# A change to a kernel

A Trainium2 kernel in Tile for eight cores. Each change is traced through the code before it is run; then its result is given, and at the end why.

## The inputs

From the reference program:

~~~python
D_MODEL = 1024
BATCH = 1
SEQ = 512
DEPTH = 1
GRID_W = 64
CTX_LEN = 256
N_MOD = 6
EPS = 1e-6
NEG_INF = -1e30
D_MIX = D_MODEL
NA_HEAD_DIM = 64
D_NA = D_MIX // 2
NA_HEADS = D_NA // NA_HEAD_DIM
NA_WIN_H = 8
NA_WIN_W = 16
RPB_H = 2 * NA_WIN_H - 1
RPB_W = 2 * NA_WIN_W - 1
D_HY = D_MIX // 4
HY_ORDER = 2
HY_SHORT = 3
HY_EMB = 33
HY_FILT = 64
HY_FAST_DECAY = 0.3
HY_SLOW_DECAY = 1.5
HY_TARGET = 1e-2
D_CF = D_MIX - D_NA - D_HY
CF_KERNEL = 31
D_IN = 3 * D_NA + (HY_ORDER + 1) * D_HY + 2 * D_CF
N_EXPERTS = 16
EC_CAPACITY = 2
EXPERT_FF = 2 * D_MODEL
kernel_name = 'hybrid_na_hyena_conformer_ecmoe_dit'
~~~

## The kernel

This version passes the check below. Parts that the changes do not touch are left out, as marked.

~~~python
import math
import numpy as np
from concourse import mybir, bass
BF = mybir.dt.bfloat16
F16 = mybir.dt.float16
F32 = mybir.dt.float32
I32 = mybir.dt.int32
ALU = mybir.AluOpType
AF = mybir.ActivationFunctionType
# ... lines 10 to 16 stand in the diff
        "b_mod": (None, ALLC),
        "na_rpb": (None, ALLC, None, None),
        "expert_w1": (None, ALLC, None, None),
        "expert_w3": (None, ALLC, None, None),
        "expert_w2": (None, ALLC, None, None),
    }
def dbg(nc, name, ap):
    pass
def _consts():
    p = np.arange(128)
    c32 = np.zeros((128, 524), np.float32)
    c32[:, 0:128] = np.eye(128)
    c32[:, 128:256] = (p[:, None] % 64 == p[None, :] % 64)
    c32[:, 256:384] = (p[None, :] == (p[:, None] + 64) % 128)
    c32[:, 384:448] = np.arange(64)[None, :]
    f = np.arange(4)[None, :] * 128 + p[:, None]
    half = np.pi * (f + 0.5) / 1024.0
# ... lines 34 to 47 stand in the diff
    c16[:, 800:832] = 1.0 / 256.0
    c16[:, 832:960] = 1.0
    a = np.arange(512)
    ang = 2 * np.pi * (((2 * a[:, None] + 1) * (2 * a[None, :] + 1)) % 4096) / 4096.0
    cs = np.stack([np.cos(ang), np.sin(ang)]).reshape(2, 4, 128, 512).transpose(2, 0, 1, 3)
    cs = np.ascontiguousarray(cs).astype(np.float16)
    pos = np.arange(512, dtype=np.float32)[:, None]
    t = pos / np.float32(511)
    fb = np.linspace(1e-4, 15, 16, dtype=np.float32)[None, :]
    an = fb * np.float32(2.0 * math.pi) * pos / np.float32(512)
    zt = np.concatenate([t, np.cos(an), -np.sin(an)], axis=1).T.astype(np.float32)
    rate = np.abs(np.linspace(math.log(1e-2) / 1.5, math.log(1e-2) / 0.3, 256, dtype=np.float32))
    dec = np.exp(-t * rate[None, :]).astype(np.float32)
    dec2 = np.stack([dec, dec], 0)
    dec2[1, 0, :] = 0.0
    dec2 = dec2.reshape(2, 4, 128, 8, 32).transpose(3, 2, 1, 0, 4)
    return c32, c16, cs, np.ascontiguousarray(zt), np.ascontiguousarray(dec2).reshape(8 * 128, 256)
def kernel(tc, ins, outs):
    nc = tc.nc
    V, S, T, P, Q = nc.vector, nc.scalar, nc.tensor, nc.gpsimd, nc.sync
    h32, h16, hcs, hzt, hdec = _consts()
    d32 = nc.inline_tensor(h32, name="c32")
    d16 = nc.inline_tensor(h16, name="c16")
    dcs = nc.inline_tensor(hcs, name="cs16")
    dzt = nc.inline_tensor(hzt, name="zt32")
    ddec = nc.inline_tensor(hdec, name="dec32")
    pid = nc.sync.partition_id()
    pers = tc.alloc_tile_pool(name="pers", bufs=1)
    mem = tc.alloc_tile_pool(name="mem", bufs=1)
    psg = tc.alloc_tile_pool(name="psg", bufs=4, space=bass.MemoryType.PSUM)
    psb = tc.alloc_tile_pool(name="psb", bufs=2, space=bass.MemoryType.PSUM)
    K = 1024
    def gps(name):
        return psg.tile([128, 512], F32, name=name, tag="g")
    def gps16(name):
        return psg.tile([128, 1024], F16, name=name, tag="g")
    def ptile(shape, dt, name):
        return pers.tile(shape, dt, name=name)
    def at(kb, shape, dt, name):
        return mem.tile(shape, dt, name=name, offset=int(kb * K))
    def rsqrt(v, y, a, src, scale, eps, iters=2):
        V.tensor_scalar(v, src, scale, eps, op0=ALU.mult, op1=ALU.add)
        V.tensor_scalar(y.bitcast(I32), v.bitcast(I32), 1, None, op0=ALU.logical_shift_right)
        V.tensor_scalar(y.bitcast(I32), y.bitcast(I32), -1.0, 1597463007.0, op0=ALU.mult, op1=ALU.add)
        for _ in range(iters):
            V.tensor_tensor(a, y, y, op=ALU.mult)
            V.scalar_tensor_tensor(a, a, -0.5, v, op0=ALU.mult, op1=ALU.mult)
            V.scalar_tensor_tensor(y, a, 1.5, y, op0=ALU.add, op1=ALU.mult)
        return y
    def rsqrt1(v, y, a, src, scale, eps, iters=2):
        V.tensor_scalar(v, src, scale, eps, op0=ALU.mult, op1=ALU.add)
        V.tensor_scalar(y.bitcast(I32), v.bitcast(I32), 1, None, op0=ALU.logical_shift_right)
        V.tensor_scalar(y.bitcast(I32), y.bitcast(I32), -1.0, 1597463007.0, op0=ALU.mult, op1=ALU.add)
        for _ in range(iters):
            V.scalar_tensor_tensor(a, y, v, y, op0=ALU.mult, op1=ALU.mult)
            V.tensor_scalar(a, a, -0.5, 1.5, op0=ALU.mult, op1=ALU.add)
            V.tensor_tensor(y, a, y, op=ALU.mult)
        return y
    ct = ptile([128, 2, 8], BF, "ct")
    wmod = at(64, [128, 8, 768], BF, "wmod")
    xn = at(76, [128, 6, 1024], BF, "xn")
    win = at(116, [128, 8, 352], BF, "win")
    k16 = ptile([128, 1024], F16, "k16")
    k32 = ptile([128, 524], F32, "k32")
    bmod = ptile([128, 6], BF, "bmod")
    n1g = ptile([128, 8], BF, "n1g")
    n2g = ptile([128, 8], BF, "n2g")
    zt = at(92, [33, 512], F32, "zt")
    f1 = ptile([33, 64], BF, "f1")
    f2 = ptile([64, 64], BF, "f2")
    f3 = ptile([64, 4, 32], BF, "f3")
    fv = ptile([64, 3], BF, "fv")
    dec = at(94, [128, 4, 2, 32], F32, "dec")
    rpb = ptile([31, 15], BF, "rpb")
    hsw = ptile([97, 3, 3, 32], BF, "hsw")
    hyd = ptile([128, 2, 32], BF, "hyd")
    wb = ptile([128, 8, 32], BF, "wb")
    cfb = ptile([128, 1], BF, "cfb")
    lng = ptile([128, 2, 8], BF, "lng")
    dk = ptile([97, 3, 96], BF, "dk")
    csm = at(128, [128, 2, 4, 512], F16, "csm")
    rw = ptile([128, 8, 16], BF, "rw")
    wout = at(136, [128, 8, 1024], BF, "wout")
    xo = ptile([128, 512], BF, "xo")
# ... lines 132 to 142 stand in the diff
    V.memset(warm[:], 0.0)
    glu = at(166, [128, 544], F16, "glu")
    up = at(161, [97, 514], F16, "up")
    V.memset(glu[:], 0.0)
    V.memset(up[0:96, 0:1], 0.0)
    V.memset(up[0:96, 513:514], 0.0)
    V.memset(wb[96:128, 7, :], 0.0)
    P.memset(dk[96:97], 0.0)
    ones128 = ptile([128, 128], F32, "ones128")
    P.memset(ones128[:], 1.0)
# ... lines 153 to 200 stand in the diff
    perm = k32[:, 256:384]
    iota64 = k32[:, 384:448]
    cosw = k32[:, 448:452]
    sinw = k32[:, 452:456]
    tcol = k32[:, 456:460]
    wmask = k32[:, 460:524]
    toks = k16[:, 128:640]
    delta4 = k16[:, 768:800]
# ... lines 209 to 228 stand in the diff
    wo = ins["w_out"][0]
    Q.dma_start(out=wout[0:64], in_=wo[0:512, :].rearrange("(r p) d -> p r d", p=64))
    Q.dma_start(out=wout[64:96], in_=wo[512:768, :].rearrange("(r p) d -> p r d", p=32))
    Q.dma_start(out=wout[96:128], in_=wo[768:1024, :].rearrange("(r p) d -> p r d", p=32))
    w13load(8, 16)
    g1f = ptile([33, 64], F32, "g1f")
    g2f = ptile([64, 64], F32, "g2f")
    g3f = ptile([64, 128], F32, "g3f")
    gv = ptile([64, 3], F32, "gv")
# ... lines 238 to 244 stand in the diff
    csl = ptile([128, 8, 2], F16, "csl")
    V.tensor_scalar(csl[:].rearrange("p k c -> p c k"), cs2[:], 0.5, None, op0=ALU.mult)
# ... lines 247 to 262 stand in the diff
            T.matmul(pm[:, 2 * j:2 * j + 2], wmod[:, k, 128 * j:128 * j + 128], csl[:, k, :], start=(k == 0), stop=(k == 7))
    ml = ptile([128, 6, 2], F32, "ml")
    mall = ptile([128, 8, 12], F32, "mall")
    V.tensor_tensor(ml[:], pm[:, 0:12].rearrange("p (j c) -> p j c", c=2), bmod[:].unsqueeze(2).to_broadcast([128, 6, 2]), op=ALU.add)
    with tc.collective(replica_groups=GROUPS, shared_outs=[mall[:]], sems=1) as cc:
# ... lines 268 to 303 stand in the diff
    pvg = phv[:, 512:1024]
    def ptx(k):
        pt = gps("ptx")
        for t in range(4):
            T.matmul(pt[:, 128 * t:128 * t + 128], xn[:, t, 128 * k:128 * k + 128], dgs[:, t, :], start=True, stop=True)
        if k % 2 == 0:
            S.activation(xt[:, k, 0:512], pt[:], AF.Identity, bias=mod(0)[:, k:k + 1], scale=am[:, 0, k:k + 1])
        else:
            V.tensor_scalar(xt[:, k, 0:512], pt[:], am[:, 0, k:k + 1], mod(0)[:, k:k + 1], op0=ALU.mult, op1=ALU.add)
    def proj(k):
        T.matmul(pha, win[:, k, 0:128], xt[:, k, 0:512], start=(k == 0), stop=(k == 7))
        T.matmul(pvg[0:96, :], win[:, k, 256:352], xt[:, k, 0:512], start=(k == 0), stop=(k == 7))
    for k in range(4):
        ptx(k)
    for k in range(8):
# ... lines 319 to 328 stand in the diff
    cfbf = ptile([128, 1], F32, "cfbf")
# ... lines 330 to 335 stand in the diff
    S.copy(up[0:96, 1:513], pha[0:96, :])
    V.tensor_scalar(sg[cq], sg[cq], 0.5, 0.5, op0=ALU.mult, op1=ALU.add)
    V.tensor_tensor(glu[cq, 12:524], pha[cq, :], sg[cq], op=ALU.mult)
# ... lines 339 to 348 stand in the diff
            k = 2 * k2 + kh
            for t in range(2):
                T.matmul(pt[:, 256 * kh + 128 * t:256 * kh + 128 * t + 128], xn[:, 4 + t, 128 * k:128 * k + 128], dgs[:, 4 + t, :], start=True, stop=True)
        for kh in range(2):
            k = 2 * k2 + kh
            if k2 % 2 == 0:
# ... lines 355 to 390 stand in the diff
    fb = at(154, [128, 4, 2, 64], F32, "fb")
    V.tensor_tensor(fb[:].rearrange("p t d (o c) -> p (t d) o c", o=2),
                    pf3[:].rearrange("p (td o c) -> p td o c", td=8, o=2),
                    dec[:].rearrange("p t d c -> p (t d) c").unsqueeze(2).to_broadcast([128, 8, 2, 32]), op=ALU.mult)
    pvt = gps16("pvt")
    for t in range(6):
        T.transpose(pvt[:, 64 * t:64 * t + 64], vT[:, 128 * t:128 * t + 128], k16[0:64, 0:64])
    vn = at(173.5, [128, 6, 64], F16, "vn")
    S.copy(vn[:].rearrange("p t c -> p (t c)"), pvt[:, 0:384])
    dbg(nc, "qT", qT[:])
    dbg(nc, "kT", kT[:])
    dbg(nc, "vn", vn[:])
    g1b = at(164, [128, 512], F16, "g1b")
    pgbs = []
    for hh in range(2):
        pgb = gps("pgb")
        T.matmul(pgb[:], k16[:, 832:960], dg1[:, 4 * hh:4 * hh + 4, :].rearrange("p a b -> p (a b)"), start=True, stop=True)
        pgbs.append(pgb)
    for hh in range(2):
        S.copy(g1b[64 * hh:64 * hh + 64, :], pgbs[hh][64 * hh:64 * hh + 64, :])
    w13load(16, 32)
    pmf = at(156, [128, 2, 4, 64], F16, "pmf")
    P.tensor_tensor(pmf[:, 0], fb[:, :, 0, :], fb[:, :, 1, :], op=ALU.add)
    V.tensor_tensor(pmf[:, 1], fb[:, :, 0, :], fb[:, :, 1, :], op=ALU.subtract)
# ... lines 415 to 417 left out
    def spec(a):
        pk = gps("pk")
        for ft in range(4):
            for cs in range(2):
                for kt in range(4):
                    T.matmul(pk[:, (cs * 4 + ft) * 64:(cs * 4 + ft) * 64 + 64], csm[:, cs, kt, 128 * ft:128 * ft + 128],
# ... lines 424 to 430 left out
        dst = (krr if a == 0 else kki)[:, :, 0].rearrange("p o f c -> p f o c")
# ... lines 432 to 489 left out
    def hy_c(n):
# ... lines 491 to 498 left out
        V.tensor_tensor(zs[:], pcv[:, 0:128].rearrange("p (t c) -> p t c", t=4), hz["dz"][:], op=ALU.add)
        zo = ptile([128, 4, 32], F32 if n == 0 else F16, f"zo{n}")
        V.tensor_tensor(zo[:], zs[:], un[:, :, 32 * n:32 * n + 32], op=ALU.mult)
        hz["z"] = zo[:]
    def hy_d():
        z = hz["z"]
        pht = gps("pht")
        for t in range(4):
            T.matmul(pht[64:96, 128 * t:128 * t + 128], z[:, t, :], id16, start=True, stop=True)
        S.copy(msrc[64:96].rearrange("p s t -> p (s t)"), pht[64:96, :])
    lnh = ptile([128, 2, 8], F32, "lnh")
    V.tensor_scalar(lnh[cq], lng[cq], 0.5, None, op0=ALU.mult)
    cen = at(185.5, [128, 8, 64], F32, "cen")
    def ln_a():
        pmu = gps("pmu")
        for r in range(8):
            T.matmul(pmu[cq, 0:64], c256[cq], cfin[cq, r, :], start=(r == 0), stop=(r == 7))
        V.tensor_tensor(cen[cq], cfin[cq], pmu[cq, 0:64].unsqueeze(1).to_broadcast([32, 8, 64]), op=ALU.subtract)
        csq = at(187.5, [128, 8, 64], F16, "csq")
        S.activation(csq[cq], cen[cq], AF.Square)
        hz["csq"] = csq
    def ln_b():
        csq = hz["csq"]
        pvr = gps("pvr")
        for r in range(8):
            T.matmul(pvr[cq, 0:64], c256[cq], csq[cq, r, :], start=(r == 0), stop=(r == 7))
        cr = ptile([128, 3, 64], F32, "cr")
        hz["rc"] = rsqrt(cr[cq, 0, :], cr[cq, 1, :], cr[cq, 2, :], pvr[cq, 0:64], 1.0, 1e-6)
    def ln_c():
        P.tensor_tensor(cen[cq], cen[cq], hz["rc"].unsqueeze(1).to_broadcast([32, 8, 64]), op=ALU.mult)
        P.tensor_tensor(cen[cq], cen[cq], lnh[cq, 0, :].unsqueeze(2).to_broadcast([32, 8, 64]), op=ALU.mult)
        P.tensor_tensor(cen[cq], cen[cq], lnh[cq, 1, :].unsqueeze(2).to_broadcast([32, 8, 64]), op=ALU.add)
        cth2 = at(179, [128, 8, 64], F16, "cth2")
        S.activation(cth2[cq], cen[cq], AF.Tanh)
        V.scalar_tensor_tensor(mixr[cq], cth2[cq], 1.0, cen[cq], op0=ALU.add, op1=ALU.mult)
    hz["z"] = un[:, :, 64:96]
# ... lines 535 to 540 stand in the diff
    dbg(nc, "kki", kki[:])
    att_b(0)
    hy_b(0)
    att_a(2)
    att_c(0)
    att_b(1)
# ... lines 547 to 556 left out
    hy_d()
    att_b(3)
    ln_c()
    att_c(3)
    dbg(nc, "msrc", msrc[:])
    with tc.collective(replica_groups=GROUPS, shared_outs=[mixr[0:96]], sems=1) as cc:
# ... lines 563 to 578 stand in the diff
    dg2 = at(154, [128, 8, 128], F16, "dg2")
    g2b = at(157, [128, 1024], F16, "g2b")
    P.tensor_tensor(dg2[:], id16.unsqueeze(1).to_broadcast([128, 8, 128]), mod(5).unsqueeze(2).to_broadcast([128, 8, 128]), op=ALU.mult)
    pgbs = []
    for hh in range(2):
        pgb = gps("pgb2")
        T.matmul(pgb[:], k16[:, 832:960], dg2[:, 4 * hh:4 * hh + 4, :].rearrange("p a b -> p (a b)"), start=True, stop=True)
        pgbs.append(pgb)
    for hh in range(2):
        S.copy(g2b[:, 512 * hh:512 * hh + 512], pgbs[hh][:])
    dbg(nc, "mixr", mixr[:])
    pxo = gps("pxo")
    for r in range(8):
        for hh in range(2):
            T.matmul(pxo[64 * hh:64 * hh + 64, :], mixr[:, r, :], wout[:, r, 512 * hh:512 * hh + 512], start=(r == 0), stop=(r == 7))
    x2 = at(152, [128, 512], F32, "x2")
    V.tensor_tensor(x2[:], pxo[:], g1b[:], op=ALU.mult)
    V.tensor_tensor(x2[:], x2[:], xo[:], op=ALU.add)
    dbg(nc, "x2", x2[:])
    jk3 = at(161, [128, 512], F32, "jk3")
    s2 = ptile([128, 1], F32, "s2")
    S.activation(jk3[:], x2[:], AF.Square, accum_out=s2[:])
    px2 = gps("px2")
    for c in range(4):
        T.transpose(px2[:, 128 * c:128 * c + 128], x2[:, 128 * c:128 * c + 128], id32)
    pst = gps("pst")
    T.matmul(pst[:, 0:1], m2, s2[:], start=True, stop=True)
    x2t = at(159, [128, 4, 128], F32, "x2t")
    S.copy(x2t[:].rearrange("p a b -> p (a b)"), px2[:])
    r2 = ptile([128, 3], F32, "r2")
# ... lines 609 to 685 stand in the diff
            for mi in range(2):
                for f in range(2):
                    o = (2 * mi + f) * 64
                    for k in range(8):
                        T.matmul(pf[:, o:o + 64], w13[e, fc, mi][:, k, 128 * f:128 * f + 128], xe[:, k, e, :], start=(k == 0), stop=(k == 7))
            sl_ = at(182.5 + 0.5 * (fc % 2), [128, 128], F32, f"sl{fc % 2}")
            S.activation(sl_[:], pf[:, 0:128], AF.Silu)
# ... lines 693 to 701 stand in the diff
    ffn1(0, 0, 3)
    gather(1)
# ... lines 704 to 724 stand in the diff
        inc = cc.remote_dma_broadcast_einops(gmat[:], gsrc[:], remote_sem=recv, rearrange="R P S F -> S P R F")
        cc.wait_inc(recv, inc, acquire=[gmat[:]])
    ffn1(1, 0, 8)
    xf = at(154, [128, 512], F32, "xf")
    ss3 = ptile([128, 2], F32, "ss3")
    epsb = ptile([128, 1], F32, "epsb")
# ... lines 731 to 733 left out
    def py_mm(q, hf):
        if hf == 0:
            hz["py"] = gps("py")
        py = hz["py"]
        for fk in range(8 * hf, 8 * hf + 8):
            for e in range(2):
                T.matmul(py[64 * e:64 * e + 64, 0:256], hT[:, e, fk, :], w2t[q, e, hf][:, fk % 8, :], start=(fk == 0), stop=(fk == 15))
    def y_send(q):
        yq = at(183.5 + 0.5 * (q % 2), [128, 256], BF, f"yq{q % 2}")
        V.scalar_tensor_tensor(yq[:], hz["py"][:, 0:256], gate[:], g2b[:, 256 * q:256 * q + 256], op0=ALU.mult, op1=ALU.mult)
        yall = at(136 + 4 * q, [128, 8, 256], BF, f"yall{q}")
        with tc.collective(replica_groups=GROUPS, shared_outs=[yall[:]], sems=1) as cc:
            (recv,) = cc.sems
            inc = cc.remote_dma_broadcast_einops(yall[:], yq[:], remote_sem=recv, repeat="R p f -> S p R f")
            cc.wait_inc(recv, inc, acquire=[yall[:]])
        yalls[q] = yall
    def combine(q):
        pc = gps("pc")
        hs = slice(64 * (q // 2), 64 * (q // 2) + 64)
        for r in range(8):
            T.matmul(pc[hs, 0:256], gmat[:, r, :], yalls[q][:, r, :], start=(r == 0), stop=(r == 7))
# ... lines 755 to 766 stand in the diff
    T.matmul(pst2[:, 0:1], m2, ss3[:, 1:2], start=False, stop=True)
    r3 = ptile([128, 2], F32, "r3")
    S.activation(r3[:, 0:1], pst2[:, 0:1], AF.Sqrt, scale=1.0 / 1024, bias=epsb[:])
    V.reciprocal(r3[:, 1:2], r3[:, 0:1])
    fo = at(184.5, [128, 512], BF, "fo")
    V.scalar_tensor_tensor(fo[:], xf[:], r3[:, 1:2], fng[:], op0=ALU.mult, op1=ALU.mult)
    fall = at(128, [128, 8, 512], BF, "fall")
    with tc.collective(replica_groups=GROUPS, shared_outs=[fall[:]], sems=1) as cc:
        (recv,) = cc.sems
        inc = cc.remote_dma_broadcast_einops(fall[:], fo[:], remote_sem=recv, repeat="R p f -> S p R f")
        cc.wait_inc(recv, inc, acquire=[fall[:]])
    for hh in range(2):
        Q.dma_start(out=outs[0][0].rearrange("(r t) d -> t r d", t=64)[:, :, 512 * hh:512 * hh + 512], in_=fall[64 * hh:64 * hh + 64])
# ... lines 780 to 782 left out
~~~

## The check

Each version is built for the chip and then run in the instruction-level simulator with its race detector on. The run must end, and the outputs must be finite and agree with the reference within bounds. A version can fail by a data race, a semaphore race, a deadlock, NaN or inf, wrong values, a read of memory that it has not written, or a refusal by the build. The simulator fills memory that was never written with NaN and refuses most reads of bytes that still belong to an earlier tile. Tile gives a tile its slot at its first write; tiles of one tag take their slots in the order in which the code first writes them, while other ready work may be reordered; a deadlock over slots is found when the kernel is built.

## Change 1, to the kernel above

~~~diff
--- before.py
+++ after.py
@@ -10,7 +10,7 @@
 AX = mybir.AxisListType
 GROUPS = [list(range(8))]
 ALLC = ("core_a", "core_b", "hbm")
-PI_LO = 3.1415925
+SIN_IN = 0.9999996
 def input_shard_spec():
     return {
         "w_mod": (None, None, ALLC),
@@ -34,14 +34,15 @@
     c32[:, 448:452] = np.cos(half) / 512.0
     c32[:, 452:456] = np.sin(half) / 512.0
     j = np.arange(4)[None, :]
-    c32[:, 456:460] = (2 * j + (p[:, None] // 64)) * 64 + p[:, None] % 64
+    c32[:, 456:460] = (p[:, None] // 16) * 64 + j * 16 + p[:, None] % 16
     col = np.arange(64)
     c0 = np.clip(col - 8, 0, 48)
     ok = (col[None, :] >= c0[:, None]) & (col[None, :] < c0[:, None] + 16)
     c32[:, 460:524] = np.where(ok, 0.0, -1e30)[p % 64]
     c16 = np.zeros((128, 1024), np.float16)
     c16[:, 0:128] = np.eye(128)
-    c16[:, 128:640] = np.arange(512)[None, :]
+    n = np.arange(512)
+    c16[:, 128:640] = ((n % 128) // 16 * 64 + n // 128 * 16 + n % 16)[None, :]
     for jj in range(31):
         c16[jj, 640 + 78 - jj] = 1.0
     c16[:, 768:800] = (p[:, None] % 32 == np.arange(32)[None, :])
@@ -132,11 +133,12 @@
     fng = ptile([128, 512], BF, "fng")
     cq = slice(96, 128)
     fl = []
-    def front(eng, out, in_, pace=4):
+    def front(eng, out, in_, big=False):
         i = eng.dma_start(out=out, in_=in_)
-        if pace and len(fl) >= pace:
-            tc.add_manual_dep(i.ins, fl[-pace].ins.name, mybir.DependencyInfo(mybir.DependencyClass.Sync, mybir.DependencyReason.DATA), reason="pace")
-        fl.append(i)
+        if big:
+            if len(fl) >= 3:
+                tc.add_manual_dep(i.ins, fl[-3].ins.name, mybir.DependencyInfo(mybir.DependencyClass.Sync, mybir.DependencyReason.DATA), reason="pace")
+            fl.append(i)
     man = tc.manual_schedule()
     man.__enter__()
     warm = ptile([128, 1], F32, "warm")
@@ -153,48 +155,55 @@
     P.memset(up[96:97, :], 1.0)
     cth = ptile([128, 2, 8], F32, "cth")
     S.activation(cth[:, 0, 0:1], warm[:], AF.Tanh)
-    front(Q, ct[:, 0, :], ins["c"][0].rearrange("(k p) -> p k", p=128), 0)
-    front(Q, ct[:, 1, :], ins["c_ctx"][:].rearrange("(k p) -> p k", p=128), 0)
+    front(Q, ct[:, 0, :], ins["c"][0].rearrange("(k p) -> p k", p=128))
+    front(Q, ct[:, 1, :], ins["c_ctx"][:].rearrange("(k p) -> p k", p=128))
     wms = ins["w_mod"][0].rearrange("(k p) f -> p k f", p=128)
     for hh in range(4):
-        front(Q, wmod[:, 2 * hh:2 * hh + 2, :], wms[:, 2 * hh:2 * hh + 2, :], 0)
+        Q.dma_start(out=wmod[:, 2 * hh:2 * hh + 2, :], in_=wms[:, 2 * hh:2 * hh + 2, :])
     S.dma_start(out=k16[:], in_=d16[:, :])
     S.dma_start(out=zt[:], in_=dzt[:, :])
     S.dma_start(out=f1[:], in_=ins["hy_filt_w1"][0])
     S.dma_start(out=fv[:, 0:1], in_=ins["hy_filt_b1"][0].unsqueeze(1))
     S.dma_start(out=fv[:, 1:2], in_=ins["hy_filt_freq"][0].unsqueeze(1))
+    S.dma_start(out=rpb[:], in_=ins["na_rpb"][0, 0].rearrange("a b -> b a"))
     S.dma_start(out=bmod[:], in_=ins["b_mod"][0].rearrange("(j p) -> p j", p=128))
-    front(Q, xn[:, 0, :], ins["x"][0, 0:128, :])
-    front(Q, f2[:], ins["hy_filt_w2"][0], 0)
-    front(Q, xn[:, 1, :], ins["x"][0, 128:256, :])
-    front(Q, fv[:, 2:3], ins["hy_filt_b2"][0].unsqueeze(1), 0)
-    front(Q, xn[:, 2, :], ins["x"][0, 256:384, :])
-    front(Q, rpb[:], ins["na_rpb"][0, 0].rearrange("a b -> b a"), 0)
-    front(Q, xn[:, 3, :], ins["x"][0, 384:512, :])
-    front(Q, n1g[:], ins["norm1_g"][0].rearrange("(k p) -> p k", p=128), 0)
+    front(Q, xn[:, 0, :], ins["x"][0, 0:128, :], True)
+    front(Q, f2[:], ins["hy_filt_w2"][0])
+    front(Q, xn[:, 1, :], ins["x"][0, 128:256, :], True)
+    front(Q, fv[:, 2:3], ins["hy_filt_b2"][0].unsqueeze(1))
+    front(Q, xn[:, 2, :], ins["x"][0, 256:384, :], True)
+    front(Q, xn[:, 3, :], ins["x"][0, 384:512, :], True)
+    front(Q, n1g[:], ins["norm1_g"][0].rearrange("(k p) -> p k", p=128))
+    wsrc = ins["w_in"][0].rearrange("(k p) f -> p k f", p=128)
+    wcols = [(0, 32, 32, 1536), (32, 32, 32, 1792), (64, 32, 32, 2048), (96, 32, 32, 2304), (320, 32, 32, 2560),
+             (256, 64, 64, 1024), (128, 64, 64, 0), (192, 64, 64, 512)]
+    for dst, w, mul, base in wcols[0:6]:
+        front(Q, win[:, :, dst:dst + w], wsrc[:, :, bass.ds(pid * mul + base, w)], True)
     for t in range(2):
-        front(Q, xn[:, 4 + t, :], ins["ctx"][0, t * 128:(t + 1) * 128, :])
-    wsrc = ins["w_in"][0].rearrange("(k p) f -> p k f", p=128)
-    for dst, w, mul, base in [(0, 32, 32, 1536), (32, 32, 32, 1792), (64, 32, 32, 2048), (96, 32, 32, 2304), (320, 32, 32, 2560),
-                              (256, 64, 64, 1024), (128, 64, 64, 0), (192, 64, 64, 512)]:
-        front(Q, win[:, :, dst:dst + w], wsrc[:, :, bass.ds(pid * mul + base, w)])
-    front(Q, k32[:], d32[:, :])
-    front(Q, f3[:], ins["hy_filt_w3"][0].rearrange("p (g c) -> p g c", g=4)[:, :, bass.ds(pid * 32, 32)], 0)
-    front(Q, dec[:].rearrange("p a b c -> p (a b c)"), ddec[bass.ds(pid * 128, 128), :], 0)
-    front(Q, csm[:], dcs[:, :, :, :])
-    front(Q, hsw[0:96], ins["hy_short_w"][0].rearrange("k (g c) -> k g c", g=3)[:, :, bass.ds(pid * 32, 32)].partition_broadcast(96), 0)
-    front(Q, dk[96:97, 1, :].rearrange("p (g c) -> p g c", g=3), ins["hy_short_b"].rearrange("o (g c) -> o g c", g=3)[:, :, bass.ds(pid * 32, 32)], 0)
+        front(Q, xn[:, 4 + t, :], ins["ctx"][0, t * 128:(t + 1) * 128, :], True)
+    for dst, w, mul, base in wcols[6:8]:
+        front(Q, win[:, :, dst:dst + w], wsrc[:, :, bass.ds(pid * mul + base, w)], True)
+    front(Q, k32[:], d32[:, :], True)
     cfw = ins["cf_dw_w"][0]
+    tiny = [(hsw[0:96], ins["hy_short_w"][0].rearrange("k (g c) -> k g c", g=3)[:, :, bass.ds(pid * 32, 32)].partition_broadcast(96)),
+            (dk[96:97, 1, :].rearrange("p (g c) -> p g c", g=3), ins["hy_short_b"].rearrange("o (g c) -> o g c", g=3)[:, :, bass.ds(pid * 32, 32)])]
     for s in range(4):
-        src = cfw[0:28, :].rearrange("(m s) c -> s m c", s=4)[s]
-        front(Q, wb[32 * s:32 * s + 32, 0:7, :], src[:, bass.ds(pid * 32, 32)].partition_broadcast(32), 0)
+        wsl = cfw[0:28, :].rearrange("(m s) c -> s m c", s=4)[s]
+        tiny.append((wb[32 * s:32 * s + 32, 0:7, :], wsl[:, bass.ds(pid * 32, 32)].partition_broadcast(32)))
         if s < 3:
-            front(Q, wb[32 * s:32 * s + 32, 7:8, :], cfw[28 + s:29 + s, bass.ds(pid * 32, 32)].partition_broadcast(32), 0)
-    front(Q, cfb[cq, :], ins["cf_dw_b"][0, bass.ds(pid * 32, 32)].unsqueeze(1), 0)
-    front(Q, hyd[:], ins["hy_bias_d"][0][:, bass.ds(pid * 32, 32)].partition_broadcast(128), 0)
-    front(Q, n2g[:], ins["norm2_g"][0].rearrange("(k p) -> p k", p=128), 0)
-    front(Q, lng[cq, 0, :], ins["cf_ln_g"][0].rearrange("(r p) -> p r", p=32), 0)
-    front(Q, lng[cq, 1, :], ins["cf_ln_b"][0].rearrange("(r p) -> p r", p=32), 0)
+            tiny.append((wb[32 * s:32 * s + 32, 7:8, :], cfw[28 + s:29 + s, bass.ds(pid * 32, 32)].partition_broadcast(32)))
+    tiny.append((cfb[cq, :], ins["cf_dw_b"][0, bass.ds(pid * 32, 32)].unsqueeze(1)))
+    tiny.append((f3[:], ins["hy_filt_w3"][0].rearrange("p (g c) -> p g c", g=4)[:, :, bass.ds(pid * 32, 32)]))
+    tiny.append((dec[:].rearrange("p a b c -> p (a b c)"), ddec[bass.ds(pid * 128, 128), :]))
+    tiny.append((hyd[:], ins["hy_bias_d"][0][:, bass.ds(pid * 32, 32)].partition_broadcast(128)))
+    tiny.append((lng[cq, 0, :], ins["cf_ln_g"][0].rearrange("(r p) -> p r", p=32)))
+    tiny.append((lng[cq, 1, :], ins["cf_ln_b"][0].rearrange("(r p) -> p r", p=32)))
+    tiny.append((rw[:], ins["router_w"][0].rearrange("(k p) e -> p k e", p=128)))
+    tiny.append((n2g[:], ins["norm2_g"][0].rearrange("(k p) -> p k", p=128)))
+    def tinies(n):
+        for _ in range(n):
+            if tiny:
+                front(Q, *tiny.pop(0))
     id16 = k16[:, 0:128]
     id32 = k32[:, 0:128]
     m2 = k32[:, 128:256]
@@ -209,20 +218,25 @@
     c256 = k16[:, 800:832]
     prev = []
     def wload(name, src):
-        n = len(prev)
+        n = len(prev) // 2
         w = at(4 * (n % 32), [128, 8, 256], BF, name)
-        i = Q.dma_start(out=w[:], in_=src)
-        if n >= 3:
-            tc.add_manual_dep(i.ins, prev[-3].ins.name, mybir.DependencyInfo(mybir.DependencyClass.Sync, mybir.DependencyReason.DATA), reason="pace")
-        prev.append(i)
+        for hf in range(2):
+            i = Q.dma_start(out=w[:, 4 * hf:4 * hf + 4, :], in_=src[:, 4 * hf:4 * hf + 4, :])
+            last = prev[-4] if len(prev) >= 4 else fl[len(prev) - 4]
+            tc.add_manual_dep(i.ins, last.ins.name, mybir.DependencyInfo(mybir.DependencyClass.Sync, mybir.DependencyReason.DATA), reason="pace")
+            prev.append(i)
         return w
     w13 = {}
     order13 = [(e, fc, mi) for e in range(2) for fc in range(8) for mi in range(2)]
     def w13load(lo, hi):
         for e, fc, mi in order13[lo:hi]:
             w13[e, fc, mi] = wload(f"w13_{e}_{fc}_{mi}", ins[("expert_w1", "expert_w3")[mi]][0, e].rearrange("(k p) f -> p k f", p=128)[:, :, 256 * fc:256 * fc + 256])
-    w13load(0, 8)
-    Q.dma_start(out=rw[:], in_=ins["router_w"][0].rearrange("(k p) e -> p k e", p=128))
+    for i in range(4):
+        tinies(3)
+        front(Q, csm[:, i // 2, 2 * (i % 2):2 * (i % 2) + 2, :], dcs[:, i // 2, 2 * (i % 2):2 * (i % 2) + 2, :], True)
+    for i in range(8):
+        w13load(i, i + 1)
+        tinies(2)
     for hh in range(2):
         Q.dma_start(out=xo[64 * hh:64 * hh + 64, :], in_=ins["x"][0, bass.ds(pid * 64, 64), 512 * hh:512 * hh + 512])
         Q.dma_start(out=fng[64 * hh:64 * hh + 64, :], in_=ins["final_norm_g"][512 * hh:512 * hh + 512].partition_broadcast(64))
@@ -238,7 +252,7 @@
     P.tensor_copy(g1f[:], f1[:])
     P.tensor_copy(gv[:, 0:2], fv[:, 0:2])
     P.tensor_copy(g2f[:], f2[:])
-    P.tensor_copy(gv[:, 2:3], fv[:, 2:3])
+    P.tensor_tensor(gv[:, 2:3], fv[:, 2:3], gv[:, 1:2], op=ALU.mult)
     S.activation(cth[:], ct[:], AF.Tanh, scale=0.5)
     cs2 = ptile([128, 2, 8], F32, "cs2")
     V.scalar_tensor_tensor(cs2[:], cth[:], 1.0, ct[:], op0=ALU.add, op1=ALU.mult)
@@ -247,16 +261,13 @@
     arg = at(96, [64, 512], F32, "arg")
     kk = at(98, [64, 512], F32, "kk")
     hs1 = at(100, [64, 512], F32, "hs1")
-    def sin_layer(ps_in, bcol):
-        V.tensor_scalar(arg[:], ps_in, gv[:, bcol:bcol + 1], gv[:, 1:2], op0=ALU.add, op1=ALU.mult)
-        V.tensor_scalar(kk[:], arg[:], 1.0 / (2 * math.pi), 12582912.0, op0=ALU.mult, op1=ALU.add)
-        V.tensor_scalar(kk[:], kk[:], -12582912.0, -2 * math.pi, op0=ALU.add, op1=ALU.mult)
-        V.tensor_tensor(arg[:], arg[:], kk[:], op=ALU.add)
-        V.tensor_scalar(arg[:], arg[:], PI_LO, -PI_LO, op0=ALU.min, op1=ALU.max)
+    def sin_layer(E):
+        E.tensor_scalar(kk[:], arg[:], 1.0 / (2 * math.pi), 12582912.0, op0=ALU.mult, op1=ALU.add)
+        E.tensor_scalar(kk[:], kk[:], -12582912.0, -2 * math.pi, op0=ALU.add, op1=ALU.mult)
+        E.tensor_tensor(arg[:], arg[:], kk[:], op=ALU.add)
     pf1 = gps("pf1")
     T.matmul(pf1[0:64, :], g1f[:], zt[:], start=True, stop=True)
-    sin_layer(pf1[0:64, :], 0)
-    S.activation(hs1[:], arg[:], AF.Sin)
+    V.tensor_scalar(arg[:], pf1[0:64, :], gv[:, 0:1], gv[:, 1:2], op0=ALU.add, op1=ALU.mult)
     pm = gps("pm")
     for j in range(6):
         for k in range(8):
@@ -268,36 +279,38 @@
         (recv,) = cc.sems
         inc = cc.remote_dma_broadcast_einops(mall[:], ml[:].rearrange("p j c -> p (j c)"), remote_sem=recv, repeat="R p f -> S p R f")
         cc.wait_inc(recv, inc, acquire=[mall[:]])
+    sin_layer(V)
+    S.activation(hs1[:], arg[:], AF.Sin, scale=SIN_IN)
     mm = mall[:].rearrange("p r (j c) -> p (r j) c", c=2)
     def mod(i, c=0):
         return mm[:, 8 * i:8 * i + 8, c]
     dbg(nc, "mall", mall[:])
-    pf2 = gps("pf2")
-    T.matmul(pf2[0:64, :], g2f[:], hs1[:], start=True, stop=True)
     pb = psb.tile([128, 64, 16], F32, name="pbias", tag="b")
     for cp in range(64):
         s0 = 640 + 63 - cp
         T.matmul(pb[0:64, cp, 0:15], k16[0:31, s0:s0 + 64], rpb[:], start=True, stop=True)
         T.matmul(pb[64:128, cp, 0:15], k16[0:31, s0:s0 + 64], rpb[:], start=True, stop=True)
+    pf2 = gps("pf2")
+    T.matmul(pf2[0:64, :], g2f[:], hs1[:], start=True, stop=True)
     ssq = ptile([128, 6], F32, "ssq")
     jk = at(88, [128, 1024], F16, "jk")
     jk2 = at(90, [128, 1024], F16, "jk2")
     rv = ptile([128, 3, 6], F32, "rv")
     dgs = at(124, [128, 6, 128], F16, "dgs")
-    S.activation(jk[:], xn[:, 0, :], AF.Square, accum_out=ssq[:, 0:1])
-    V.scalar_tensor_tensor(jk2[:], xn[:, 1, :], 1.0, xn[:, 1, :], op0=ALU.mult, op1=ALU.mult, accum_out=ssq[:, 1:2])
-    sin_layer(pf2[0:64, :], 2)
-    S.activation(jk[:], xn[:, 2, :], AF.Square, accum_out=ssq[:, 2:3])
-    S.activation(hs1[:], arg[:], AF.Sin)
-    S.activation(jk[:], xn[:, 3, :], AF.Square, accum_out=ssq[:, 3:4])
-    V.scalar_tensor_tensor(jk2[:], xn[:, 4, :], 1.0, xn[:, 4, :], op0=ALU.mult, op1=ALU.mult, accum_out=ssq[:, 4:5])
-    S.activation(jk[:], xn[:, 5, :], AF.Square, accum_out=ssq[:, 5:6])
-    rsqrt(rv[:, 0, :], rv[:, 1, :], rv[:, 2, :], ssq[:], 1.0 / 1024, 1e-6)
-    for t in range(6):
+    for t in range(4):
+        S.activation(jk[:], xn[:, t, :], AF.Square, accum_out=ssq[:, t:t + 1])
+    rsqrt(rv[:, 0, 0:4], rv[:, 1, 0:4], rv[:, 2, 0:4], ssq[:, 0:4], 1.0 / 1024, 1e-6)
+    for t in range(4):
         V.tensor_scalar(dgs[:, t, :], id16, rv[:, 1, t:t + 1], None, op0=ALU.mult)
     am = ptile([128, 3, 8], F32, "am")
     V.scalar_tensor_tensor(am[:, 0, :], mod(1), 1.0, n1g[:], op0=ALU.add, op1=ALU.mult)
     V.scalar_tensor_tensor(am[:, 1, :], mod(1, 1), 1.0, n1g[:], op0=ALU.add, op1=ALU.mult)
+    S.activation(arg[:], pf2[0:64, :], AF.Identity, bias=gv[:, 2:3], scale=gv[:, 1:2])
+    sin_layer(P)
+    w2b = at(152, [128, 16, 64], BF, "w2b")
+    for hh in range(2):
+        sl = slice(64 * hh, 64 * hh + 64)
+        S.copy(w2b[sl, hh:hh + 15, :], pb[sl, :, 0:15].rearrange("p c d -> p d c"))
     xt = at(102, [128, 8, 768], F16, "xt")
     phv = psb.tile([128, 1024], F32, name="phv", tag="b")
     pha = phv[:, 0:512]
@@ -319,10 +332,14 @@
         proj(k)
         if k + 4 < 8:
             ptx(k + 4)
+    S.activation(jk[:], xn[:, 4, :], AF.Square, accum_out=ssq[:, 4:5])
+    V.scalar_tensor_tensor(jk2[:], xn[:, 5, :], 1.0, xn[:, 5, :], op0=ALU.mult, op1=ALU.mult, accum_out=ssq[:, 5:6])
     pqk = gps("pqk")
     for k in range(8):
         T.matmul(pqk[:], win[:, k, 128:256], xt[:, k, 0:512], start=(k == 0), stop=(k == 7))
     P.tensor_tensor(dk[0:96], hsw[0:96].rearrange("p k g c -> p k (g c)"), k16[0:96, 0:96].unsqueeze(1).to_broadcast([96, 3, 96]), op=ALU.mult)
+    msk = ptile([128, 64], BF, "msk")
+    P.tensor_copy(msk[:], wmask)
     cfl = ptile([128, 8, 32], BF, "cfl")
     P.tensor_tensor(cfl[:], wb[:], delta4.unsqueeze(1).to_broadcast([128, 8, 32]), op=ALU.mult)
     P.tensor_copy(g3f[:], f3[:].rearrange("p a b -> p (a b)"))
@@ -330,6 +347,7 @@
     P.tensor_copy(cfbf[cq], cfb[cq])
     dg1 = at(126, [128, 8, 128], F16, "dg1")
     P.tensor_tensor(dg1[:], id16.unsqueeze(1).to_broadcast([128, 8, 128]), mod(2).unsqueeze(2).to_broadcast([128, 8, 128]), op=ALU.mult)
+    S.activation(hs1[:], arg[:], AF.Sin, scale=SIN_IN)
     sg = at(122, [128, 512], F32, "sg")
     vT = at(172, [64, 768], F16, "vT")
     S.activation(sg[cq], pvg[64:96, :], AF.Tanh, scale=0.5)
@@ -339,10 +357,32 @@
     for s in range(3):
         V.tensor_copy(glu[32 * s:32 * s + 32, 15 - s:527 - s], glu[cq, 12:524])
     S.copy(vT[:, 0:512], pvg[0:64, :])
+    rsqrt(rv[:, 0, 4:6], rv[:, 1, 4:6], rv[:, 2, 4:6], ssq[:, 4:6], 1.0 / 1024, 1e-6)
+    for t in range(4, 6):
+        V.tensor_scalar(dgs[:, t, :], id16, rv[:, 1, t:t + 1], None, op0=ALU.mult)
     qT = at(168.5, [64, 512], F16, "qT")
     kT = at(170, [64, 768], F16, "kT")
     V.tensor_scalar(qT[:], pqk[0:64, :], 0.125, None, op0=ALU.mult)
     S.copy(kT[:, 0:512], pqk[64:128, :])
+    pu = gps("pu")
+    for t in range(4):
+        for k in range(3):
+            T.matmul(pu[:, 96 * t:96 * t + 96], up[:, 128 * t + k:128 * t + k + 128], dk[:, k, :], start=(k == 0), stop=(k == 2))
+    un = at(162.5, [128, 4, 96], F32, "un")
+    S.copy(un[:].rearrange("p t c -> p (t c)"), pu[:, 0:384])
+    dbg(nc, "un", un[:])
+    pcf = gps("pcf")
+    for m in range(8):
+        T.matmul(pcf[cq, :], cfl[:, m, :], glu[:, 4 * m:4 * m + 512], start=(m == 0), stop=(m == 7))
+    msrc = at(180, [128, 8, 64], F16, "msrc")
+    mixr = ptile([128, 8, 64], F16, "mixr")
+    cfin = at(181, [128, 8, 64], F16, "cfin")
+    S.activation(msrc[cq].rearrange("p s t -> p (s t)"), pcf[cq, :], AF.Identity, bias=cfbf[cq, 0:1])
+    with tc.collective(replica_groups=GROUPS, shared_outs=[cfin[cq]], sems=1) as cc:
+        (recv,) = cc.sems
+        inc = cc.remote_dma_broadcast_einops(cfin[cq], msrc[cq], remote_sem=recv, rearrange="R P S F -> S P R F")
+        cc.wait_inc(recv, inc, acquire=[cfin[cq]])
+    dbg(nc, "cfin", cfin[cq])
     for k2 in range(4):
         pt = gps("ptc")
         for kh in range(2):
@@ -355,36 +395,11 @@
                 S.activation(xt[:, k, 512:768], pt[:, 256 * kh:256 * kh + 256], AF.Identity, bias=mod(0, 1)[:, k:k + 1], scale=am[:, 1, k:k + 1])
             else:
                 V.tensor_scalar(xt[:, k, 512:768], pt[:, 256 * kh:256 * kh + 256], am[:, 1, k:k + 1], mod(0, 1)[:, k:k + 1], op0=ALU.mult, op1=ALU.add)
-    pu = gps("pu")
-    for t in range(4):
-        for k in range(3):
-            T.matmul(pu[:, 96 * t:96 * t + 96], up[:, 128 * t + k:128 * t + k + 128], dk[:, k, :], start=(k == 0), stop=(k == 2))
-    un = at(162.5, [128, 4, 96], F32, "un")
-    S.copy(un[:].rearrange("p t c -> p (t c)"), pu[:, 0:384])
-    dbg(nc, "un", un[:])
     pkv = gps("pkv")
     for k in range(8):
         T.matmul(pkv[:, 0:256], win[:, k, 192:320], xt[:, k, 512:768], start=(k == 0), stop=(k == 7))
     S.copy(kT[:, 512:768], pkv[0:64, 0:256])
     V.tensor_copy(vT[:, 512:768], pkv[64:128, 0:256])
-    pcf = gps("pcf")
-    for m in range(8):
-        T.matmul(pcf[cq, :], cfl[:, m, :], glu[:, 4 * m:4 * m + 512], start=(m == 0), stop=(m == 7))
-    msrc = at(180, [128, 8, 64], F16, "msrc")
-    mixr = ptile([128, 8, 64], F16, "mixr")
-    cfin = at(181, [128, 8, 64], F16, "cfin")
-    w2b = at(152, [128, 16, 64], BF, "w2b")
-    msk = ptile([128, 64], BF, "msk")
-    P.tensor_copy(msk[:], wmask)
-    for hh in range(2):
-        sl = slice(64 * hh, 64 * hh + 64)
-        S.copy(w2b[sl, hh:hh + 15, :], pb[sl, :, 0:15].rearrange("p c d -> p d c"))
-    S.activation(msrc[cq].rearrange("p s t -> p (s t)"), pcf[cq, :], AF.Identity, bias=cfbf[cq, 0:1])
-    with tc.collective(replica_groups=GROUPS, shared_outs=[cfin[cq]], sems=1) as cc:
-        (recv,) = cc.sems
-        inc = cc.remote_dma_broadcast_einops(cfin[cq], msrc[cq], remote_sem=recv, rearrange="R P S F -> S P R F")
-        cc.wait_inc(recv, inc, acquire=[cfin[cq]])
-    dbg(nc, "cfin", cfin[cq])
     pf3 = gps("pf3")
     for t in range(4):
         T.matmul(pf3[:, 128 * t:128 * t + 128], hs1[:, 128 * t:128 * t + 128], g3f[:], start=True, stop=True)
@@ -535,6 +550,16 @@
     hy_a(0)
     att_a(0)
     spec(0)
+    V.scalar_tensor_tensor(am[:, 2, :], mod(4), 1.0, n2g[:], op0=ALU.add, op1=ALU.mult)
+    rwf = ptile([128, 8, 16], F32, "rwf")
+    reff = ptile([128, 8, 16], F32, "reff")
+    lb = ptile([64, 16], F32, "lb")
+    P.tensor_copy(rwf[:], rw[:])
+    P.tensor_tensor(reff[:], rwf[:], am[:, 2, :].unsqueeze(2).to_broadcast([128, 8, 16]), op=ALU.mult)
+    plb = gps("plb")
+    for k in range(8):
+        T.matmul(plb[0:64, 0:16], mod(3)[:, k:k + 1].to_broadcast([128, 64]), rwf[:, k, :], start=(k == 0), stop=(k == 7))
+    V.tensor_copy(lb[:], plb[0:64, 0:16])
     att_a(1)
     spec(1)
     dbg(nc, "krr", krr[:])
@@ -563,16 +588,6 @@
         (recv,) = cc.sems
         inc = cc.remote_dma_broadcast_einops(mixr[0:96], msrc[0:96], remote_sem=recv, rearrange="R P S F -> S P R F")
         cc.wait_inc(recv, inc, acquire=[mixr[0:96]])
-    V.scalar_tensor_tensor(am[:, 2, :], mod(4), 1.0, n2g[:], op0=ALU.add, op1=ALU.mult)
-    rwf = ptile([128, 8, 16], F32, "rwf")
-    reff = ptile([128, 8, 16], F32, "reff")
-    lb = ptile([128, 16], F32, "lb")
-    P.tensor_copy(rwf[:], rw[:])
-    P.tensor_tensor(reff[:], rwf[:], am[:, 2, :].unsqueeze(2).to_broadcast([128, 8, 16]), op=ALU.mult)
-    plb = gps("plb")
-    for k in range(8):
-        T.matmul(plb[:, 0:16], mod(3)[:, k:k + 1].to_broadcast([128, 128]), rwf[:, k, :], start=(k == 0), stop=(k == 7))
-    V.tensor_copy(lb[:], plb[:, 0:16])
     tie = at(168.5, [128, 4, 512], BF, "tie")
     for j in range(4):
         V.tensor_scalar(tie[:, j, :], toks, tcol[:, j:j + 1], -2e-38, op0=ALU.is_lt, op1=ALU.mult)
@@ -609,77 +624,64 @@
     rs2 = rsqrt1(r2[:, 0:1], r2[:, 1:2], r2[:, 2:3], pst[:, 0:1], 1.0 / 1024, 1e-6)
     xh2 = at(156, [128, 512], F16, "xh2")
     V.tensor_scalar(xh2[:], x2[:], rs2, None, op0=ALU.mult)
-    xhall = at(128, [128, 8, 512], F16, "xhall")
+    xhall = at(128, [128, 4, 2, 512], F16, "xhall")
     pl = gps("pl")
     for hh in range(2):
         for c in range(4):
-            for d in range(2):
-                T.matmul(pl[64 * d:64 * d + 64, 0:16], x2t[:, c, 64 * hh:64 * hh + 64], reff[:, 4 * hh + c, :], start=(hh == 0 and c == 0), stop=(hh == 1 and c == 3))
-    lg = ptile([128, 16], F32, "lg")
-    V.scalar_tensor_tensor(lg[:], pl[:, 0:16], rs2, lb[:], op0=ALU.mult, op1=ALU.add)
-    sm = ptile([128, 4], F32, "sm")
+            T.matmul(pl[0:64, 0:16], x2t[:, c, 64 * hh:64 * hh + 64], reff[:, 4 * hh + c, :], start=(hh == 0 and c == 0), stop=(hh == 1 and c == 3))
+    lg = ptile([64, 16], F32, "lg")
+    V.scalar_tensor_tensor(lg[:], pl[0:64, 0:16], rs2[0:64], lb[:], op0=ALU.mult, op1=ALU.add)
+    sm = ptile([64, 4], F32, "sm")
     V.reduce_max(sm[:, 0:1], lg[:], axis=AX.X, negate=True)
-    ex = ptile([128, 16], F32, "ex")
+    ex = ptile([64, 16], F32, "ex")
     S.activation(ex[:], lg[:], AF.Exp, bias=sm[:, 0:1], accum_out=sm[:, 2:3])
     V.reciprocal(sm[:, 3:4], sm[:, 2:3])
-    aff = ptile([128, 8, 2], F32, "aff")
+    aff = ptile([64, 8, 2], F32, "aff")
     V.tensor_scalar(aff[:].rearrange("p r e -> p (r e)"), ex[:], sm[:, 3:4], None, op0=ALU.mult)
     dbg(nc, "aff", aff[0:64].rearrange("p r e -> p (r e)"))
-    cola = ptile([128, 8, 2], F32, "cola")
+    cola = ptile([128, 4, 2], F32, "cola")
     with tc.collective(replica_groups=GROUPS, shared_outs=[cola[:]], sems=1) as cc:
         (recv,) = cc.sems
-        inc = cc.remote_dma_broadcast_einops(cola[:], aff[:], remote_sem=recv, rearrange="R P S F -> S P R F")
+        inc = cc.remote_dma_broadcast_einops(cola[:], aff[:], remote_sem=recv, rearrange="R (q t) S e -> S (R t) q e", sizes={"q": 4, "t": 16})
         cc.wait_inc(recv, inc, acquire=[cola[:]])
     with tc.collective(replica_groups=GROUPS, shared_outs=[xhall[:]], sems=1) as cc:
         (recv,) = cc.sems
-        inc = cc.remote_dma_broadcast_einops(xhall[:], xh2[:], remote_sem=recv, repeat="R p f -> S p R f")
+        inc = 0
+        for g in range(2):
+            inc += cc.remote_dma_broadcast_einops(xhall[:, :, g, :], xh2[64 * g:64 * g + 64, :], remote_sem=recv, repeat="R (q t) f -> S (R t) q f", sizes={"q": 4, "t": 16})
         cc.wait_inc(recv, inc, acquire=[xhall[:]])
-    da = at(136, [64, 2, 8, 64], F32, "da")
+    da = at(136, [128, 2, 4, 128], F32, "da")
     rows = []
     for e in range(2):
-        V.tensor_tensor(da[:, e], k32[0:64, 0:64].unsqueeze(1).to_broadcast([64, 8, 64]), cola[0:64, :, e].unsqueeze(2).to_broadcast([64, 8, 64]), op=ALU.mult)
+        V.tensor_tensor(da[:, e], id32.unsqueeze(1).to_broadcast([128, 4, 128]), cola[:, :, e].unsqueeze(2).to_broadcast([128, 4, 128]), op=ALU.mult)
         prw = gps("prw")
-        T.matmul(prw[:], ones128[0:64, :], da[:, e].rearrange("p a b -> p (a b)"), start=True, stop=True)
+        T.matmul(prw[:], ones128[:], da[:, e].rearrange("p a b -> p (a b)"), start=True, stop=True)
         rows.append(prw)
-    colp = ptile([128, 4, 2], F32, "colp")
-    cola4 = cola[:].rearrange("p (j r) e -> p j r e", r=2)
-    V.tensor_copy(colp[0:64], cola4[0:64, :, 0, :])
-    V.tensor_copy(colp[64:128], cola4[64:128, :, 1, :])
-    hl = ptile([64, 2, 8, 2], F16, "hl")
-    ce = cola[0:64].rearrange("p r e -> p e r")
-    V.tensor_copy(hl[:, :, :, 0], ce)
-    V.tensor_tensor(hl[:, :, :, 1], ce, hl[:, :, :, 0], op=ALU.subtract)
+    hl = ptile([128, 2, 4, 2], F16, "hl")
+    ce = cola[:].rearrange("p q e -> p e q")
     rank = ptile([128, 2, 4], F32, "rank")
-    rkf = ptile([128, 2, 4, 2], F32, "rkf")
-    oh = at(172.5, [128, 2, 8, 64], F16, "oh")
+    oh = at(172.5, [128, 2, 4, 64], F16, "oh")
     cmp = at(174.5, [128, 512], F32, "cmp")
     xe = at(166, [128, 8, 2, 64], F16, "xe")
     hT = at(176.5, [128, 2, 16, 64], BF, "hT")
     def ranks(e):
         for j in range(4):
-            V.scalar_tensor_tensor(cmp[:], rows[e][:], colp[:, j, e:e + 1], tie[:, j, :],
+            V.scalar_tensor_tensor(cmp[:], rows[e][:], cola[:, j, e:e + 1], tie[:, j, :],
                                    op0=ALU.subtract, op1=ALU.is_gt, accum_out=rank[:, e, j:j + 1])
-        prk = gps("prk")
-        T.matmul(prk[:, 0:4], perm, rank[:, e, :], start=True, stop=True)
-        V.tensor_copy(rkf[0:64, e, :, 0], rank[0:64, e, :])
-        V.tensor_copy(rkf[64:128, e, :, 1], rank[64:128, e, :])
-        V.tensor_copy(rkf[0:64, e, :, 1], prk[0:64, 0:4])
-        V.tensor_copy(rkf[64:128, e, :, 0], prk[64:128, 0:4])
-        V.tensor_tensor(oh[:, e], iota64.unsqueeze(1).to_broadcast([128, 8, 64]), rkf[:, e].rearrange("p j r -> p (j r)").unsqueeze(2).to_broadcast([128, 8, 64]), op=ALU.is_equal)
+        V.tensor_tensor(oh[:, e], iota64.unsqueeze(1).to_broadcast([128, 4, 64]), rank[:, e, :].unsqueeze(2).to_broadcast([128, 4, 64]), op=ALU.is_equal)
     def gather(e):
         pgx = [gps("pgx0"), gps("pgx1")]
+        for g in range(2):
+            for c in range(4):
+                for q in range(4):
+                    T.matmul(pgx[g][:, 64 * c:64 * c + 64], xhall[:, q, g, 128 * c:128 * c + 128], oh[:, e, q, :], start=(q == 0), stop=(q == 3))
         for c in range(4):
-            for r in range(8):
-                for hh in range(2):
-                    sl = slice(64 * hh, 64 * hh + 64)
-                    T.matmul(pgx[hh][:, 64 * c:64 * c + 64], xhall[sl, r, 128 * c:128 * c + 128], oh[sl, e, r, :], start=(r == 0), stop=(r == 7))
-        for c in range(4):
-            for hh in range(2):
-                k = 4 * hh + c
-                if hh == 1 and e == 1:
-                    V.tensor_scalar(xe[:, k, e, :], pgx[hh][:, 64 * c:64 * c + 64], am[:, 2, k:k + 1], mod(3)[:, k:k + 1], op0=ALU.mult, op1=ALU.add)
+            for g in range(2):
+                k = 4 * g + c
+                if g == 1:
+                    V.tensor_scalar(xe[:, k, e, :], pgx[g][:, 64 * c:64 * c + 64], am[:, 2, k:k + 1], mod(3)[:, k:k + 1], op0=ALU.mult, op1=ALU.add)
                 else:
-                    S.activation(xe[:, k, e, :], pgx[hh][:, 64 * c:64 * c + 64], AF.Identity, bias=mod(3)[:, k:k + 1], scale=am[:, 2, k:k + 1])
+                    S.activation(xe[:, k, e, :], pgx[g][:, 64 * c:64 * c + 64], AF.Identity, bias=mod(3)[:, k:k + 1], scale=am[:, 2, k:k + 1])
     def ffn1(e, lo, hi):
         for fc in range(lo, hi):
             pf = gps("pf")
@@ -693,9 +695,8 @@
             V.tensor_tensor(hT[:, e, 2 * fc:2 * fc + 2, :].rearrange("p a b -> p (a b)"), sl_[:], pf[:, 128:256], op=ALU.mult)
     w2t = {}
     def w2load(q):
-        for hf in range(2):
-            for e in range(2):
-                w2t[q, e, hf] = wload(f"w2_{q}_{e}_{hf}", ins["expert_w2"][0, e].rearrange("(k p) d -> p k d", p=128)[:, 8 * hf:8 * hf + 8, 256 * q:256 * q + 256])
+        for hf, e in ((0, 0), (0, 1), (1, 0), (1, 1)):
+            w2t[q, e, hf] = wload(f"w2_{q}_{e}_{hf}", ins["expert_w2"][0, e].rearrange("(k p) d -> p k d", p=128)[:, 8 * hf:8 * hf + 8, 256 * q:256 * q + 256])
     ranks(0)
     gather(0)
     ranks(1)
@@ -704,21 +705,25 @@
     ffn1(0, 3, 8)
     for q in range(4):
         w2load(q)
+    V.tensor_copy(hl[:, :, :, 0], ce)
+    V.tensor_tensor(hl[:, :, :, 1], ce, hl[:, :, :, 0], op=ALU.subtract)
     pgt = gps("pgt")
     poh = gps16("poh")
     for e in range(2):
-        for r in range(8):
-            T.matmul(pgt[64 * e:64 * e + 64, 0:2], oh[0:64, e, r, :], hl[:, e, r, :], start=(r == 0), stop=(r == 7))
+        for q in range(4):
+            T.matmul(pgt[64 * e:64 * e + 64, 0:2], oh[:, e, q, :], hl[:, e, q, :], start=(q == 0), stop=(q == 3))
     for e in range(2):
-        for r in range(8):
-            T.transpose(poh[64 * e:64 * e + 64, 64 * r:64 * r + 64], oh[0:64, e, r, :], k16[0:64, 0:64])
+        for q in range(4):
+            T.transpose(poh[64 * e:64 * e + 64, 128 * q:128 * q + 128], oh[:, e, q, :], id16)
     gts = ptile([128, 2], F32, "gts")
     V.tensor_copy(gts[:], pgt[:, 0:2])
     gate = ptile([128, 1], F32, "gate")
     V.tensor_tensor(gate[:], gts[:, 0:1], gts[:, 1:2], op=ALU.add)
     dbg(nc, "gate", gate[:])
     gsrc = at(180.5, [128, 8, 64], F16, "gsrc")
-    S.copy(gsrc[:].rearrange("p a b -> p (a b)"), poh[:, 0:512])
+    for e in range(2):
+        es = slice(64 * e, 64 * e + 64)
+        S.copy(gsrc[es].rearrange("p r (q t) -> p r q t", q=4), poh[es, 0:512].rearrange("p (q r t) -> p r q t", q=4, r=8))
     gmat = at(181.5, [128, 8, 64], F16, "gmat")
     with tc.collective(replica_groups=GROUPS, shared_outs=[gmat[:]], sems=1) as cc:
         (recv,) = cc.sems
@@ -755,12 +760,21 @@
         cs_ = slice(256 * (q % 2), 256 * (q % 2) + 256)
         V.tensor_tensor(xf[hs, cs_], pc[hs, 0:256], x2[hs, cs_], op=ALU.add)
         S.activation(jk3[hs, cs_], xf[hs, cs_], AF.Square, accum_out=ss3[hs, q % 2:q % 2 + 1])
-    for q in range(4):
-        py_mm(q, 0)
-        if q > 0:
-            combine(q - 1)
-        py_mm(q, 1)
-        y_send(q)
+    py_mm(0, 0)
+    py_mm(0, 1)
+    y_send(0)
+    py_mm(1, 0)
+    py_mm(1, 1)
+    y_send(1)
+    py_mm(2, 0)
+    py_mm(2, 1)
+    y_send(2)
+    combine(0)
+    py_mm(3, 0)
+    combine(1)
+    py_mm(3, 1)
+    y_send(3)
+    combine(2)
     combine(3)
     pst2 = gps("pst2")
     T.matmul(pst2[:, 0:1], m2, ss3[:, 0:1], start=True, stop=False)
~~~

### Trace

1. The diff in order.
- `PI_LO` becomes `SIN_IN`. `c32[:, 456:460]` (`tcol`) and `c16[:, 128:640]` (`toks`) get a new token order.
- `front` paces only `big` loads. The input loads are reordered, small ones go through `tiny`, and `csm` comes in four pieces.
- `wload` loads in halves paced by `prev[-4]` or `fl`.
- `sin_layer` takes an engine and loses its clamp; `gv[:, 2:3]` becomes a product.
- `pf2`, `w2b`, `ssq`, `dgs`, `pu`, `pcf` and the `cfin` collective move.
- `plb`, `lb`, `reff` move before the mixr collective; `lb`, `lg`, `sm`, `ex`, `aff` shrink to 64 rows.
- `cola`, `xhall`, `da`, `oh`, `hl` become 128 partitions by 4 columns; `ranks`, `gather`, `poh`, `gsrc` follow.
- The tail orders `py_mm`, `y_send`, `combine` anew.

2. Loads: can an index leave `fl`, or a small load be lost? Big loads are 4 of xn, 6 of win, 2 of xn, 2 of win, k32 and 4 of csm, 19 in all. The first w13 halves use `fl[-4]`, `fl[-3]`, `fl[-2]`, `fl[-1]`; the fifth uses `prev[-4]`, the first half. All edges point backwards. `tiny` holds hsw, dk, 7 pieces of wb, cfb, f3, dec, hyd, 2 of lng, rw and n2g, 17 in all. `tinies(3)` four times takes 12, and `tinies(2)` takes the other 5 within three trips. Each load is therefore coded before its reader. The csm pieces (0,0:2), (0,2:4), (1,0:2), (1,2:4) cover the tile.

3. `n = len(prev) // 2` is taken before the halves are added, so the offsets are 0, 4, and so on. The halves cover k 0:4 and 4:8. `w13load(16, 32)` writes 64 to 128 KiB, over wmod, xn, win, xt, hs1, dec, dgs and dg1. Are all readers coded earlier? pkv reads win and xt, pf3 reads hs1, `fb` reads dec, and pgb reads dg1; all stand above that call.

4. Sine: `arg = (pf1 + b) * freq` in layer one. Layer two computes `freq*pf2 + gv[:, 2:3]` with `gv[:, 2:3] = b2*freq`, the same value. `gv[:, 1:2]` is written by the earlier `P.tensor_copy(gv[:, 0:2], fv[:, 0:2])`. Does `sin_layer(P)` touch PSUM? Its operands are `arg` and `kk`, both SBUF; only ScalarE reads pf2. The Trainium skill's PSUM page forbids GpSimd there, and this obeys. Without the clamp, the scale 0.9999996 shrinks pi by about 1.26e-6. Rounding near a half turn can exceed pi by a similar amount only for a large argument lying almost on the edge, so this leaves a small numerical risk. Any such value gives a sine near zero unless the range is refused.

5. Is there a loop among the engines? V computes `arg` from pf1 and runs layer one after `ml`; S makes hs1; T makes pf2 after the pb matmuls; S makes `arg`; P reduces it; S makes hs1 after the projections are coded. P's `dk` stands after `sin_layer(P)`, whose input does not need dk. The chain only goes forward. pf2 is read before the first ptx, so its slot comes free. pb is drained into w2b before phv takes its buffer of tag `b`.

6. Split norm: columns 0:4 of ssq are written by S before `rsqrt` on 0:4, and `dgs` 0 to 3 precede ptx. Columns 4 and 5 are written before the second rsqrt, and dgs 4 and 5 precede ptc. w2b covers 152 to 154 KiB, and fb starts at 154. un covers 162.5 to 164; up ends near 162.004. msrc 180 to 181 and cfin 181 to 182 are disjoint.

7. pu and pcf: `up` is filled by memsets and `S.copy(up[0:96, 1:513], ...)`, dk by P and a load from `tiny`, glu by V, cfl and cfbf by P. All stand above the moved matmuls. The short-lived plb is read at once by `V.tensor_copy(lb[:], ...)`, after spec(0) has needed and returned a slot of the same tag. What att_a holds is among the lines left out.

8. Token order. Source row `q*16 + t` of core R goes to partition `R*16 + t`, column q, so the token is `64R + 16q + t`. `tcol` at p=17, j=2 is 64+32+1 = 97: R=1, q=2, t=1 gives 97. `toks` at n = 2*128+17 = 273 gives 64+32+1 = 97. At n=511: 448+48+15 = 511. fp16 holds these. The row from `ones128` and `da` is q*128+m, the same order.

9. Ranks: `cola[:, j, e:e + 1]` is a [128,1] scalar matching `tie[:, j, :]`. `oh` [128,4,64] matches `rank[:, e, :]`. Gather contracts 128 partitions for q = 0 to 3, output [128,64], with each group closed before the next start in its bank. pgx0 is read by S and pgx1 by V, different tiles. xhall takes 4*2*512*2 = 8192 bytes, 128 to 136 KiB; da takes 4096 bytes from 136, after pxo's read of wout.

10. Collectives: `(q t)` on the source puts partition steps in two dims. The Trainium skill's DMA page says a later dim that steps whole partitions mis-addresses. Does the send emit that? The helper that forms descriptors is not printed, so this stays open. For xhall, two sends add to one `inc`, and the single wait needs the total, so no partial count suffices.

11. Return path: poh column `128q + 16r + t`; `"p (q r t) -> p r q t"` with q=4, r=8 moves it to gsrc[r, 16q + t], the owner's local row. At q=3, r=7, t=15 column 511 reaches [7, 63]. The copy has three free dims and reads fp16 PSUM from ScalarE, which is allowed. pgt contracts oh with hl [128,2]; hl is written just above. `rs2[0:64]` matches the 64-row `pl`.

12. Tail: each `y_send(q)` follows both halves of `py_mm(q, ...)`, before `hz["py"]` is replaced. Each `combine(q)` follows its send: combine(0) after y_send(2), combine(3) after y_send(3). yall tiles lie at 136, 140, 144, 148, ending at 152, below x2. yq2 reuses yq0's place as a new tile.

13. No certain fault was found. The riskiest new access is the split-partition send into cola and xhall. The consistent order of `tcol`, `toks`, `da` and gsrc closes the values, and `wait_inc(recv, inc, acquire=[xhall[:]])` closes the ordering; the helper's descriptors remain unseen. The forecast is that it passes.

Verdict before the run: it passes the check (chance of passing: 75 in 100).

### Result

The version passed the check.

## Why change 1 passed

A near version read memory that it had not written, or went out of bounds:

~~~text
concourse.bass_interp.WorkerFailure: Worker process crashed during simulation: 1 (exit code 1), 2 (exit code 1), 3 (exit code 1), 4 (exit code 1), 5 (exit code 1), 6 (exit code 1), 7 (exit code 1), 8 (exit code 1)
Worker 1 raised RuntimeError: Attempt to read data for sbuf tensor g2f_259 (id: 55) accessed memory that's uninitialized
(The other workers' errors are in this exception's `raised`, and on stderr.)
~~~

From that version to this one:

~~~diff
--- before.py
+++ after.py
@@ -252,4 +252,6 @@
     P.tensor_copy(g1f[:], f1[:])
     P.tensor_copy(gv[:, 0:2], fv[:, 0:2])
+    P.tensor_copy(g2f[:], f2[:])
+    P.tensor_tensor(gv[:, 2:3], fv[:, 2:3], gv[:, 1:2], op=ALU.mult)
     S.activation(cth[:], ct[:], AF.Tanh, scale=0.5)
     cs2 = ptile([128, 2, 8], F32, "cs2")
@@ -296,6 +298,4 @@
     rv = ptile([128, 3, 6], F32, "rv")
     dgs = at(124, [128, 6, 128], F16, "dgs")
-    P.tensor_copy(g2f[:], f2[:])
-    P.tensor_tensor(gv[:, 2:3], fv[:, 2:3], gv[:, 1:2], op=ALU.mult)
     for t in range(4):
         S.activation(jk[:], xn[:, t, :], AF.Square, accum_out=ssq[:, t:t + 1])
~~~

The most easily broken place is where the second filter layer's weights are filled. The change moves `T.matmul(pf2[0:64, :], g2f[:], hs1[:], start=True, stop=True)` below the pb matmuls and turns the b2 copy into `P.tensor_tensor(gv[:, 2:3], fv[:, 2:3], gv[:, 1:2], op=ALU.mult)`.

What keeps it right is that `P.tensor_copy(g2f[:], f2[:])` and that product stand directly after `P.tensor_copy(gv[:, 0:2], fv[:, 0:2])`, above the pf2 matmul and above `S.activation(arg[:], pf2[0:64, :], AF.Identity, bias=gv[:, 2:3], scale=gv[:, 1:2])`.

The near version had both Pool lines after `dgs = at(124, ...)`, below the pf2 matmul. Dependencies follow the order in which accesses are traced, so the matmul had no earlier writer of g2f to wait for. Its message names exactly that tile: the read of `g2f_259` "accessed memory that's uninitialized". The gv product had also moved, yet it stayed above its reader, so only g2f fails. The rule comes from the message and the code's order.

The split-partition sends ran too: their values agreed in the simulator, whose pass settles nothing about the chip.

The trace in hindsight. The forecast was right, but no step checked the line that the near version broke. Step 4 traced `gv[:, 2:3]` and `gv[:, 1:2]` and left out who writes `g2f` before pf2. Step 5 listed "T makes pf2 after the pb matmuls" with hs1 as its only input.

Step 7 is unsupported in "after spec(0) has needed and returned a slot of the same tag": the printed code shows only that spec(0) takes `pk` with `gps`; its last reader is left out, so the return was a guess.

Step 5 treats the draining of `pb` as what frees a buffer for `phv`, which is false: `psb` has `bufs=2`, and `pb` and `phv` are the first two tiles of tag `b`, so `phv` takes the other buffer whether or not `pb` has been drained.

Recounted and right: 19 big loads, 17 tiny ones, token 97 at n = 273.

The result settles step 4's sine doubt for these inputs and step 10's addressing in the simulator only. Step 7 also rested on att_a, which is left out.

To carry over. When a change moves a matmul or the casts that prepare its operands, check for each operand tile that its writer stands earlier in the code than the moved read, since a write traced later orders nothing before that read.
